# A change to a kernel

A Trainium2 kernel in raw Bass. Each change is traced through the code before it is run; then its result is given, and at the end why.

## The inputs

From the reference program:

~~~python
D_MODEL = 1024
BATCH = 1
SEQ = 256
DEPTH = 2
DEC_BATCH = 8
DEC_SEQ = 1
PAST_LEN = 2048
PAGE_SIZE = 128
S5_WIDTH = D_MODEL // 2
S5_GROUP = 16
S5_GROUPS = S5_WIDTH // S5_GROUP
S5_STATE = 64
GDN_HEAD_DIM = 128
GDN_WIDTH = D_MODEL // 2
GDN_HEADS = GDN_WIDTH // GDN_HEAD_DIM
GDN_CONV = 4
GDN_CHUNK = 64
QKV_WIDTH = 3 * GDN_WIDTH
D_FF = (7 * D_MODEL) // 2
N_EXPERTS = 8
TOP_K = 2
N_DENSE = (DEPTH + 1) // 2
N_MOE = DEPTH // 2
N_MOD = 6
NORM_EPS = 1e-6
L2_EPS = 1e-6
IN_SIZES = (S5_WIDTH, QKV_WIDTH, GDN_WIDTH, GDN_HEADS, GDN_HEADS, D_MODEL, D_MODEL)
IN_COLS = S5_WIDTH + QKV_WIDTH + GDN_WIDTH + 2 * GDN_HEADS + 2 * D_MODEL
kernel_name = 'hybrid_s5_gdn_adaln_moe_step'
~~~

The reference program's inputs, by name, type and shape:

~~~text
x_prompt: float32 [1, 256, 1024]
x_sample: float32 [8, 1, 1024]
c_prompt: float32 [1, 1024]
c_sample: float32 [8, 1024]
state_s5_re: float32 [2, 8, 32, 64]
state_s5_im: float32 [2, 8, 32, 64]
state_gdn: float32 [2, 8, 4, 128, 128]
state_conv: float32 [2, 8, 3, 1536]
g_mix: float32 [2, 1024]
g_ffn: float32 [2, 1024]
g_final: float32 [1024]
w_ada: float32 [2, 1024, 6144]
b_ada: float32 [2, 6144]
w_in: float32 [2, 1024, 4616]
s5_lambda_re: float32 [2, 32, 64]
s5_lambda_im: float32 [2, 32, 64]
s5_log_dt: float32 [2, 32]
s5_b_re: float32 [2, 32, 64, 16]
s5_b_im: float32 [2, 32, 64, 16]
s5_c_re: float32 [2, 32, 16, 64]
s5_c_im: float32 [2, 32, 16, 64]
s5_d: float32 [2, 512]
w_s5_glu: float32 [2, 512, 2048]
gdn_conv_w: float32 [2, 4, 1536]
gdn_a_log: float32 [2, 4]
gdn_dt_bias: float32 [2, 4]
gdn_norm_w: float32 [2, 128]
w_gdn_out: float32 [2, 512, 1024]
w_out: float32 [2, 1024, 1024]
w_ffn_gate_up: float32 [1, 1024, 7168]
w_ffn_down: float32 [1, 3584, 1024]
w_router: float32 [1, 1024, 8]
b_router: float32 [1, 8]
w_exp_gate_up: float32 [1, 8, 1024, 7168]
w_exp_down: float32 [1, 8, 3584, 1024]
~~~

## The kernel

This version passes the check below. Parts that the changes do not touch are left out, as marked.

~~~python
import math
from contextlib import ExitStack
import numpy as np
import concourse.bass as bass
from concourse import mybir
ALU = mybir.AluOpType
ACT = mybir.ActivationFunctionType
AX = mybir.AxisListType
F32 = mybir.dt.float32
F32R = mybir.dt.float32r
I32 = mybir.dt.int32
P = 128
D = 1024
SEQ = 256
NB = 8
N = SEQ + NB
KD = D // P
DEPTH = 2
S5W = D // 2
G5, C5, ST = 32, 16, 64
UT = S5W // P
JT = G5 * ST // P
HD = 128
NH = 4
QT = 3 * NH
TAPS = 4
HALF = SEQ // 2
NC = SEQ // HALF
FF = 7 * D // 2
FT = FF // P
NE = 8
CAP = 128
PASSES = -(-N // CAP)
# ... lines 34 to 38 left out
ADA_S = KD * 2
S5_STEPS = JT
ADA_IN = ([(0, 1), (0, 2), (1, 0)], [(1, 1), (1, 2)])
# ... lines 42 to 47 left out
CH = 512
NCH = FF // CH
COLS = {}
# ... lines 51 to 63 stand in the diff
            return ctx.enter_context(nc.sbuf_tensor(name, shape, dt))
        sems = {}
        def sem(name):
            if name not in sems:
                sems[name] = ctx.enter_context(nc.semaphore(name))
            return sems[name]
        xT = sb("xT", [P, KD, N])
        hT = sb("hT", [P, KD, N])
        slab = sb("slab", [P, QT * (3 + N) + QT * N])
        raw = slab[:, 0:QT * (3 + N)].rearrange("p (a b) -> p a b", b=3 + N)
        cv = slab[:, QT * (3 + N):].rearrange("p (a b) -> p a b", b=N)
        arena = sb("arena", [P, 2 * FT * N])
        ring = sb("ring", [P, RING, SLOT * P])
# ... lines 77 to 82 stand in the diff
        ones = sb("ones", [P, P])
        cT = sb("cT", [P, KD, 32])
        mods = sb("mods", [P, DEPTH, ADA_T, 1 + NB])
        whi = sb("whi", [P, SPL, SLOT * P], F32R)
        wlo = sb("wlo", [P, SPL, SLOT * P], F32R)
        s5s = sb("s5s", [P, DEPTH, JT, 2, NB])
# ... lines 89 to 92 left out
        cvo = sb("cvo", [P, QT, 1 + NB, 3])
        rstd = sb("rstd", [P, N])
        tmp = sb("tmp", [P, 2, N])
        ssb = tmp[:, 1, :]
        sm = sb("sm", [P, 19, JT])
# ... lines 98 to 103 stand in the diff
        ktk = sb("ktk", [NH * NB, P])
        ini = sb("ini", [P, 4])
        rt = sb("rt", [P, 3, NE])
# ... lines 107 to 110 left out
        bank = [ctx.enter_context(nc.psum_tensor(f"bank{b}", [P, 512], F32)) for b in range(8)]
        where = lambda t: nc.lookup_mls(t).memorylocations[0].addr
        arena_at, slab_at = where(arena), where(slab)
        def over(name, shape, base, at, dt=F32R):
# ... lines 115 to 117 left out
        uT, zs = over("uT", [P, UT, N], where(whi), behind, F32), over("zs", [P, NH, N], where(whi), behind + UT * N, F32)
        ident, upper, strict, blk, blkT = (masks[:, i, :] for i in range(5))
        def ar(at, *shape):
            n = int(np.prod(shape))
            v = arena[:, at:at + n]
            if len(shape) == 2:
                return v.rearrange("p (a b) -> p a b", b=shape[1])
            if len(shape) == 3:
                return v.rearrange("p (a b c) -> p a b c", b=shape[1], c=shape[2])
            return v
# ... lines 128 to 137 stand in the diff
        onrm = hT[:, 0:NH, :]
        mats = {}
# ... lines 140 to 152 left out
        PAIR = 2 * CAP
# ... lines 154 to 163 left out
        iota = ar(at_e + 4 * CH + D + N + 3 * PAIR + 3 * CAP, PASSES * CAP)
        def col(l, name, i=0, w=None):
            at, width = COLS[name]
            return cols[:, l, at + i:at + i + (width - i if w is None else w)]
# ... lines 168 to 171 left out
        def open_bank(pe, name, readers=1):
            b = len(order) % ROT
            if reads[b]:
                pe.wait_ge(free[b], reads[b])
            reads[b] += readers
            group[name] = (b, len(order) // ROT + 1, reads[b])
            order.append(name)
            return bank[b]
        def filled(eng, name):
            b, n, _ = group[name]
            eng.wait_ge(full[b], n)
            return bank[b]
        def gives(ins, name):
            ins.then_inc(free[group[name][0]], 1)
# ... lines 186 to 188 left out
        def taken(eng, name):
            b, _, n = group[name]
            eng.wait_ge(free[b], n)
# ... lines 192 to 219 left out
        def takes(eng, ins, name):
            gives(ins, name)
            b, _, n = group[name]
            eng.wait_ge(free[b], n)
# ... lines 224 to 253 left out
            return [c for c in range(NCH) if m == KD * (c + 1) + SPL - 1]
        def turned_after(m):
# ... lines 256 to 267 stand in the diff
        def _(pe):
            def rms(tag):
                ps = open_bank(pe, ("rms",) + tag)
# ... lines 271 to 276 left out
            def close(ins, name):
                ins.then_inc(full[group[name][0]], 1)
            def project(name, rhs, kt, readers=1):
                ps = open_bank(pe, name, readers)
                for k in range(kt):
                    ins = mm(pe, ps[:, 0:N], rhs(k), k == 0, k == kt - 1)
                close(ins, name)
            def tok_logits(name, w):
                ps = open_bank(pe, name)
                for g in range(3):
                    m = P if g < 2 else NB
                    for k in range(KD):
# ... lines 289 to 301 stand in the diff
                    ins = fn(ps[:, h * P:(h + 1) * P], h)
                close(ins, name)
            def one(a, b):
                return lambda o, h: pe.matmul(o, a(h), b(h), start=True, stop=True)
            rounds = {"n": 0, "slots": 0}
            def ada_slots(n):
                for _ in range(n):
                    at = rounds["slots"] % ADA_S
                    if at == 0 and rounds["n"]:
                        pe.wait_ge(sem("ada_copied"), rounds["n"])
                    first = True
                    for jj in range(2):
                        j = 2 * (at % 2) + jj
                        w = [weights(pe) for _ in range(4)][0]
                        i = (stream.pos if stream.blk else stream.pos - 1) % RING
                        ins = pe.matmul(bank[7][32 * j:32 * j + 32, :], cT[:, at // 2, :],
                                        ring[:, i, 512 * jj:512 * jj + 512], start=at // 2 == 0, stop=at // 2 == KD - 1,
                                        tile_position=(0, 32 * j))
                        if first and stream.owed:
                            ins.then_inc(used, 1)
                        first, stream.owed = False, True
                    rounds["slots"] += 1
                    if at == ADA_S - 1:
                        ins.then_inc(sem("ada_full"), 1)
                        rounds["n"] += 1
            def ada_turn(l, rd):
                pe.wait_ge(sem("ada_copied"), rounds["n"])
                name = ("adt", l, rd)
                ps = open_bank(pe, name)
                for t in range(4):
                    ins = pe.transpose(ps[:, t * P:(t + 1) * P], adas[:, t * P:(t + 1) * P], ident)
                close(ins, name)
            def mixer(l):
                if l == 0:
                    pe.wait_ge(sem("cs_done"), 1)
                    ada_slots(ADA_S)
                    pe.wait_ge(ld["masks"], 16)
# ... lines 339 to 345 left out
                project(("in", l, 0), h_tile, KD)
                for m in range(1, UT):
                    project(("in", l, m), lambda k: hT[:, k, :], KD)
# ... lines 349 to 376 stand in the diff
                    if u < 2 * KD:
                        project(("in", l, UT + S5_STEPS + u), lambda k: hT[:, k, :], KD)
                    else:
                        m = u - 2 * KD
                        if m == 0:
                            pe.wait_ge(sem("gelu_done"), UT * (l + 1))
# ... lines 383 to 405 left out
                def merged_tile(k):
                    pe.wait_ge(sem("merged"), KD * l + k + 1)
                    return hT[:, k, :]
                project(("wo", l, 0), merged_tile, KD)
                for m in range(1, KD):
# ... lines 411 to 426 stand in the diff
                    return lambda h: cv[:, h, P * c:P * c + P]
                def k(c):
# ... lines 429 to 448 left out
                at = lambda n, c: (lambda h: mats[n][c][:, h, :])
# ... lines 450 to 557 left out
            def dense():
                drained()
                BODY = 4 * RING
                with pe.Fori(0, UP_S // BODY) as it:
                    for s in range(BODY):
                        f, half = s // 2, s % 2
# ... lines 564 to 715 left out
        def _(sp):
            def segment(n0, n1, before, gone, each):
                def load(n, at=None):
                    sp.dma_start(ring[:, n % RING, :], w_in[n if at is None else at]).then_inc(landed[n % RING], 16)
# ... lines 720 to 759 left out
            sp.dma_start(y_out, hT[:, :, :]).then_inc(sem("y_out"), 16)
            sp.wait_ge(sem("y_out"), 16)
        @block.scalar
        def _(act):
            act.wait_ge(sem("c_zero"), 1)
            act.dma_start(cT[:, :, 0:1 + NB], c_in).then_inc(ld["c"], 16)
            act.dma_start(xT[:, :, :], x_in).then_inc(ld["x"], 16)
            act.dma_start(cols[:, :, :], cols_in).then_inc(ld["cols"], 16)
            act.dma_start(masks[:, :, :], masks_in).then_inc(ld["masks"], 16)
# ... lines 769 to 774 stand in the diff
            act.dma_start(wr[:, :, :], wr_in).then_inc(ld["wr"], 16)
            act.wait_ge(ld["c"], 16)
            act.activation(cT[:, :, :], cT[:, :, :], ACT.Silu).then_inc(sem("cs_done"), 1)
            act.wait_ge(ld["x"], 16)
            def squares(done=None, n=0):
                for k in range(KD):
                    if done:
                        act.wait_ge(sem(done), n + k + 1)
# ... lines 783 to 786 left out
            def shift(l, at, n):
                for k in range(KD):
                    act.wait_ge(sem("h_scaled"), KD * n + k + 1)
                    act.activation(hT[:, k, 0:SEQ], hT[:, k, 0:SEQ], ACT.Identity,
                                   bias=mods[:, l, at + k, 0:1]).then_inc(sem("h_act"), 1)
            def ada_copy(n):
# ... lines 793 to 795 left out
                act.activation(adas[:, :], bank[7][:, :], ACT.Copy).then_inc(sem("ada_copied"), 1)
# ... lines 797 to 807 left out
            def mixer(l):
# ... lines 809 to 816 left out
                act.wait_ge(ld["cols"], 16)
                for m in range(UT + S5_STEPS):
# ... lines 819 to 826 left out
                    else:
                        ins = act.activation(zs[:, m - UT - QT, :], ps, ACT.Silu)
                    gives(ins, name)
                    if UT <= m < UT + QT:
# ... lines 831 to 836 stand in the diff
                    act.wait_ge(sem("conv_done"), l + 1)
                    v = cv[:, NH * i:NH * i + NH, :]
                    then(act, act.activation(v, v, ACT.Silu), "cv_silu")
                for i in range(UT):
                    if i == UT - 1:
                        fill(0)
                    act.wait_ge(sem("y_sum"), UT * l + i + 1)
                    act.activation(uT[:, i, :], uT[:, i, :], ACT.Gelu_apprx_tanh).then_inc(sem("gelu_done"), 1)
# ... lines 845 to 848 left out
                act.activation(gd[:, 3, 0:NH], col(l, "a_log"), ACT.Exp).then_inc(sem("a_ln"), 1)
# ... lines 850 to 901 left out
                act.dma_start(s0, gdn_in[l]).then_inc(sem("s0_in"), 16)
# ... lines 903 to 911 left out
            def high(r, land, m, count):
                act.wait_ge(landed[r], land)
                act.wait_ge(sem("spl_used"), count)
                act.activation(whi[:, m % SPL, :], ring[:, r, :], ACT.Copy).then_inc(sem("hi_done"), 1)
# ... lines 916 to 923 left out
            for half in range(2):
                i = slice(4 * half, 4 * half + 4)
                act.wait_ge(sem("h_act"), KD + 4 * (half + 1))
                act.activation(hh[:, i, :], hT[:, i, :], ACT.Copy).then_inc(sem("hh_done"), 1)
# ... lines 928 to 933 stand in the diff
                act.wait_ge(sem("act_done"), it * (BODY // 2) + (f + 1))
                act.activation(sg[:, f % 2, :], bank[2 * (f % 2)][:, 0:N], ACT.Silu).then_inc(sem("silu_done"), 1)
                act.wait_ge(sem("act_done"), it * (BODY // 2) + (f + 2))
                act.activation(ahi[:, bass.ds(it * (BODY // 2) + f, 1), :], sg[:, f % 2:f % 2 + 1, :],
                               ACT.Copy).then_inc(sem("ah_done"), 1)
# ... lines 939 to 957 left out
            act.dma_start(iota, iota_in).then_inc(ld["iota"], 16)
# ... lines 959 to 969 left out
            class Experts:
                def gathered(self, i, pg):
                    act.wait_ge(sem("gather_full"), pg * 4 + (i + 1))
                    act.activation(gh[:, 2 * i:2 * i + 2, :], both(bank[2 * (i % 2)]),
                                   ACT.Copy).then_inc(sem("gh_done"), 1)
                def rows(self, g):
                    act.wait_ge(sem("ywt_done"), g + 1)
                    for half in range(2):
                        act.wait_ge(sem("ye_full"), g * 2 + (half + 1))
# ... lines 979 to 1010 left out
        def _(v):
            def d(ins):
                then(v, ins, "v")
            def bc(ap, shape):
                return ap.broadcast_to(shape)
# ... lines 1016 to 1037 left out
            def c_(i):
                return sm[:, i, :]
            def tt(o, a, b, op):
                d(v.tensor_tensor(o, a, b, op))
# ... lines 1042 to 1062 left out
            def ada_mod(l, rd):
                name = ("adt", l, rd)
                ps = filled(v, name)[:, :].rearrange("p (t j x) -> p j t x", t=4, j=4)[:, :, :, 0:1 + NB]
                o = mods[:, l, 16 * rd:16 * rd + 16, :].rearrange("p (j t) b -> p j t b", t=4)
                b = col(l, "b_ada", 16 * rd, 16).rearrange("p (j t) -> p j t", t=4)
                takes(v, v.tensor_tensor(o, ps, bc(b[:, :, :, None], [P, 4, 4, 1 + NB]), ALU.add), name)
            dt, mag, th, k, r, co, si = (c_(i) for i in range(7))
# ... lines 1070 to 1075 left out
            def s5_rotation(l):
# ... lines 1077 to 1097 left out
                v.tensor_copy(c_(11), co).then_inc(sem("rot_done"), 1)
            def s5_gain(l):
# ... lines 1100 to 1117 left out
                W = [P, JT, 32]
                krb, kib = bc(kr[:, :, None], W), bc(ki[:, :, None], W)
                cr, ci, o, o2 = cpk[:, :, 0, :], cpk[:, :, 1, :], ckk[:, :, 0, :], ckk[:, :, 1, :]
                scr = sx[:, :, :].rearrange("p a b -> p (a b)").rearrange("p (a b) -> p a b", b=32)
                tt(o, cr, krb, ALU.mult)
                tt(scr, ci, kib, ALU.mult)
                tt(o, o, scr, ALU.subtract)
                tt(o2, cr, kib, ALU.mult)
                tt(scr, ci, krb, ALU.mult)
# ... lines 1127 to 1142 stand in the diff
                tt(e, br, A[2], ALU.mult)
                tt(a, a, e, ALU.add)
                tt(e, bi, A[3], ALU.mult)
                tt(a, a, e, ALU.subtract)
                tt(b, sr, A[1], ALU.mult)
                tt(e, si, A[0], ALU.mult)
                tt(b, b, e, ALU.add)
                tt(e, br, A[3], ALU.mult)
                tt(b, b, e, ALU.add)
                takes(v, v.tensor_tensor(e, bi, A[2], ALU.mult), name)
                tt(si, b, e, ALU.add)
                v.tensor_copy(sr, a).then_inc(sem("s_smp"), 1)
                v.wait_ge(sem("s_smp"), l + 1)
# ... lines 1156 to 1187 stand in the diff
                tt(o[:, :, 0], fr, c_(16), ALU.mult)
                tt(o[:, :, 0], o[:, :, 0], e, ALU.subtract)
                tt(e, fi, c_(16), ALU.mult)
                tt(o[:, :, 1], fr, c_(17), ALU.mult)
                v.tensor_tensor(o[:, :, 1], o[:, :, 1], e, ALU.add).then_inc(sem("s5o_done"), 1)
            def conv_tile(l, i):
# ... lines 1194 to 1196 left out
                v.wait_ge(sem("tap_done"), QT * l + i + 1)
                for t in range(1, TAPS):
                    d(v.scalar_tensor_tensor(o, raw[:, i, t:t + SEQ], w(t), o, ALU.mult, ALU.add))
            def conv_samples(l):
                W = [P, QT, NB]
# ... lines 1202 to 1212 left out
                if l:
                    v.wait_ge(sem("cv_out"), 16)
                d(v.tensor_copy(cvo[:, :, 0, :], raw[:, :, SEQ:SEQ + 3]))
                d(v.tensor_copy(cvo[:, :, 1:1 + NB, 0:2], conv0[:, l, :, :, 1:3]))
                v.tensor_copy(cvo[:, :, 1:1 + NB, 2], raw[:, :, 3 + SEQ:3 + N]).then_inc(sem("cvo_done"), 1)
                v.wait_ge(sem("cvo_done"), l + 1)
# ... lines 1219 to 1253 left out
            def gdn(l, fill):
# ... lines 1255 to 1340 left out
            def gdn_samples(l, fill):
                hb = NH * NB
                W = [NB, NH, NB]
# ... lines 1344 to 1367 left out
                v.tensor_tensor(oT[:, :, SEQ:N], r(o), r(t), ALU.add).then_inc(sem("os_done"), 1)
# ... lines 1369 to 1373 left out
                v.tensor_copy(ini[:, 3:4], eg[:, 0:1]).then_inc(sem("vm_done"), 1)
# ... lines 1375 to 1380 left out
            def gdn_output(l, fill):
# ... lines 1382 to 1385 left out
                v.tensor_copy(ini[:, 3:4], onrm[:, 0, 0:1]).then_inc(sem("on_ss"), 1)
# ... lines 1387 to 1401 left out
            def mixer(l):
# ... lines 1403 to 1405 left out
                if l == 0:
                    v.wait_ge(ld["cols"], 16)
                    v.wait_ge(ld["x"], 16)
                    s5_decay(0)
                    s5_rotation(0)
# ... lines 1411 to 1428 stand in the diff
                s5_output(l, UT - 1)
                s5_last(l)
                v.tensor_copy(ini[:, 3:4], s5o[:, 0, 0, 0:1]).then_inc(sem("s5_free"), 1)
# ... lines 1432 to 1437 left out
                v.tensor_copy(ini[:, 3:4], s_pr[:, 0, 0:1]).then_inc(sem("sp_done"), 1)
# ... lines 1439 to 1441 left out
                for m in range(KD):
                    name = ("go", l, m)
                    takes(v, v.tensor_tensor(hT[:, m, :], gates[:, KD + m, :], filled(v, name)[:, 0:N], ALU.mult), name)
                    v.tensor_tensor(hT[:, m, :], hT[:, m, :], gates[:, m, :], ALU.add).then_inc(sem("merged"), 1)
# ... lines 1446 to 1450 left out
            def residual(src, at, done, mod, tiles=range(KD)):
                for m in tiles:
# ... lines 1453 to 1459 left out
                    v.tensor_copy(ini[:, 3:4], mod[:, at + m, 0:1]).then_inc(sem(done), 1)
            def s5_output(l, i):
# ... lines 1462 to 1465 left out
                v.tensor_copy(ini[:, 3:4], uT[:, i, 0:1]).then_inc(sem("y_sum"), 1)
            def route():
# ... lines 1468 to 1477 left out
                br = col(1, "b_router")
# ... lines 1479 to 1481 left out
                W = [P, 3, NE, NE]
# ... lines 1483 to 1612 left out
            def dense_tile(it, f):
# ... lines 1614 to 1618 left out
                v.tensor_tensor(alo[:, i, :], sg[:, f % 2:f % 2 + 1, :], ahi[:, i, :].bitcast(F32),
                                ALU.subtract).then_inc(sem("al_done"), 1)
# ... lines 1621 to 1629 left out
            done = 0
# ... lines 1631 to 1652 left out
            v.tensor_copy(ini[:, 3:4], ssb[:, 0:1]).then_inc(sem("ss_done"), 1)
# ... lines 1654 to 1656 left out
                v.scalar_tensor_tensor(hT[:, k, :], xT[:, k, :], col(0, "g_final", k, 1), rstd[:, :],
                                       ALU.mult, ALU.mult).then_inc(sem("y_done"), 1)
        @block.gpsimd
        def _(pool):
            pool.memset(cT[:, :, :], 0.0).then_inc(sem("c_zero"), 1)
            def p(ins):
# ... lines 1663 to 1671 stand in the diff
                while n < HALF:
                    W = [P, JT, n]
                    c, s = cosT[:, :, 0:n], sinT[:, :, 0, 0:n]
                    co, so, x = cosT[:, :, n:2 * n], sinT[:, :, 0, n:2 * n], sinT[:, :, 1, n:2 * n]
                    cb, sbb = cd[:, :, None].broadcast_to(W), sd[:, :, None].broadcast_to(W)
                    p(pool.tensor_tensor(co, c, cb, ALU.mult))
                    p(pool.tensor_tensor(x, s, sbb, ALU.mult))
                    p(pool.tensor_tensor(co, co, x, ALU.subtract))
# ... lines 1680 to 1714 stand in the diff
                pool.dma_start(gdnp_out[l], s_pr).then_inc(sem("sp_out"), 16)
# ... lines 1716 to 1735 left out
def _fm(a):
    r, f = a.shape
    return a.T.reshape(f // P, P, r).transpose(1, 0, 2)
def _const():
# ... lines 1740 to 1747 left out
    masks = np.stack([m[n] for n in MASKS], axis=1).astype(np.float32)
    iota = np.broadcast_to(np.arange(PASSES * CAP, dtype=np.float32), (P, PASSES * CAP)).copy()
    sel = np.broadcast_to((np.arange(NE)[None, :] < np.arange(NE)[:, None]).astype(np.float32), (P, NE, NE)).copy()
    return masks, iota, sel
def layouts(i):
# ... lines 1753 to 1755 left out
    masks, iota, sel = _const()
    feat = lambda v: v.reshape(-1, P).T
    row = lambda v: np.broadcast_to(v[None, :], (P, v.shape[0]))
    cols = []
    for l in L:
        dt = np.repeat(i["s5_log_dt"][l], ST)
        parts = dict(g_mix=feat(i["g_mix"][l]), g_ffn=feat(i["g_ffn"][l]), b_ada=feat(i["b_ada"][l]),
# ... lines 1763 to 1781 stand in the diff
    ab = S5W + 3 * NH * HD + NH * HD
    wab = np.stack([i["w_in"][l][:, ab:ab + 2 * NH].reshape(KD, P, 2 * NH).transpose(1, 0, 2) for l in L], axis=1)
# ... lines 1784 to 1787 left out
    parts = [ada(0, 0)]
    for l in L:
        w = i["w_in"][l]
        w = _slots(_flat(_blocks(np.concatenate([w[:, :ab], w[:, ab + 2 * NH:]], axis=1))))
        glu = _slots(_pairs(i["w_s5_glu"][l]))
# ... lines 1793 to 1800 stand in the diff
    for e in range(NE):
# ... lines 1802 to 1808 stand in the diff
def kernel(**inputs):
    import concourse.bacc as bacc
# ... lines 1811 to 1822 left out
    s5 = r["out_s5"].transpose(0, 3, 4, 2, 1).reshape(DEPTH, 2, 1 + NB, G5, ST)
# ... lines 1824 to 1828 left out
    return tuple(np.ascontiguousarray(a) for a in out)
~~~

## The check

Each version is built for the chip and then run in the instruction-level simulator with its race detector on. The run must end, and the outputs must be finite and agree with the reference within bounds. A version can fail by a data race, a semaphore race, a deadlock, NaN or inf, wrong values, a read of memory that it has not written, or a refusal by the build. The simulator fills memory that was never written with NaN and refuses most reads of bytes that still belong to an earlier tile.

## Change 1, to the kernel above

~~~diff
--- before.py
+++ after.py
@@ -51,13 +51,13 @@
 _at = 0
 for _n, _w in (("g_mix", KD), ("g_ffn", KD), ("b_ada", ADA_T), ("s5_d", UT), ("conv_w", TAPS * QT), ("gdn_w", 1),
                ("lam_re", JT), ("lam_im", JT), ("log_dt", JT), ("a_log", NH), ("dt_bias", NH), ("g_final", KD),
-               ("b_router", NE)):
+               ("b_router", NE), ("quad", 4)):
     COLS[_n] = (_at, _w)
     _at += _w
 NCOL = _at
 MASKS = ["ident", "upper", "strict", "blk", "blkT", "lev0", "lev1", "lev2"]
 BASE = 16
-def trunk_program(nc, x_in, c_in, cols_in, masks_in, iota_in, sel_in, bpk_in, cpk_in, s5s_in, gdn_in, conv_in,
+def trunk_program(nc, x_in, c_in, cols_in, masks_in, iota_in, sel_in, bpk_in, cpk_in, bt_in, s5s_in, gdn_in, conv_in,
                   wab_in, wr_in, w_in, y_out, s5_out, gdnp_out, gdns_out, conv_out):
     with ExitStack() as ctx:
         def sb(name, shape, dt=F32):
@@ -77,6 +77,7 @@
         bpk = sb("bpk", [P, UT, 2, P])
         cpk = sb("cpk", [P, JT, 2, 32])
         ckk = sb("ckk", [P, JT, 2, 32])
+        bt = sb("bt", [P, JT, 2, 32])
         cols = sb("cols", [P, DEPTH, NCOL])
         masks = sb("masks", [P, len(MASKS), P])
         selw = sb("selw", [P, NE, NE])
@@ -98,6 +99,7 @@
         pw = sb("pw", [P, 7, JT])
         smi = sb("smi", [P, JT], I32)
         sx = sb("sx", [P, 4, JT * NB])
+        mu = sx[:, 3, :]
         gd = sb("gd", [P, 12, 3 * NH])
         dg = sb("dg", [NB, 2, NH, NB])
         rowb = sb("rowb", [P, 2, NH * NB])
@@ -128,10 +130,15 @@
         B1 = 1024
         cosT = ar(0, JT, HALF)
         sinT = ar(2 * B1, JT, 2, HALF)
-        st = ar(6 * B1, 8, 2, SEQ)
-        wrot = ar(10 * B1, 2, SEQ)
-        rrot = [ar(10 * B1 + 512, 2, SEQ), ar(11 * B1, 2, SEQ)]
-        prot = ar(11 * B1 + 512, 2, SEQ)
+        STW = HALF + 4
+        st = ar(6 * B1, 8, 2, STW)
+        at_r = 6 * B1 + 16 * STW
+        quad4 = lambda at: arena[:, at:at + 512].rearrange("p (j c t) -> p j c t", j=2, c=2)
+        wrot, rrot, prot = quad4(at_r), [quad4(at_r + 512), quad4(at_r + 1024)], quad4(at_r + 1536)
+        kbd = ar(at_r + 2048, UT, P)
+        abt = ar(at_r + 2560, JT, 2, 32)
+        abk = arena[:, 12 * B1:13 * B1].rearrange("p (u c s) -> p u c s", u=UT, c=2)
+        cka = ar(13 * B1, JT, 2, 32)
         sq = ar(6 * B1, KD, N)
         xsq = cv[:, 0:KD, :]
         nrm = ar(0, KD, N)
@@ -256,12 +263,12 @@
             return [c for c in range(NCH) if m == KD * (c + 1) + TURN + SPL]
         UNITS = [4, 1, 4, 2, 2] + [0] * 7 + [1] * 3 + [0] * 4 + [1, 2, 2, 3]
         assert sum(UNITS) == 3 * KD
-        Y_AFTER = [6, 10, 14]
+        Y_AFTER = [7, 11, 15]
         def units(step):
             return range(sum(UNITS[:step]), sum(UNITS[:step + 1]))
         def ada_ends(l):
             n = len(ADA_IN[l])
-            return [-(-ADA_S * (i + 1) // n) - 1 for i in range(n)]
+            return [2 * -(-ADA_S * (i + 1) // (2 * n)) - 1 for i in range(n)]
         def count_rms(tag):
             return {("mix", 0): 1, ("ffn", 0): 2, ("mix", 1): 3, ("ffn", 1): 4, ("end", 0): 5}[tag]
         @block.tensor
@@ -289,13 +296,41 @@
                         ins = pe.matmul(ps[0:m, 8 * g:8 * g + 8], hT[:, k, P * g:P * g + m], w[:, k, :],
                                         start=k == 0, stop=k == KD - 1)
                 close(ins, name)
-            def bu(l, j):
-                ps = open_bank(pe, ("bu", l, j))
-                a = 32 * (j % 4)
-                for c in range(2):
-                    ins = pe.matmul(ps[:, c * SEQ:(c + 1) * SEQ], bpk[a:a + 32, j // 4, c, :],
-                                    uT[a:a + 32, j // 4, 0:SEQ], start=True, stop=True)
-                close(ins, ("bu", l, j))
+            def bu(l, i):
+                ps = [open_bank(pe, ("bu", l, 2 * i + h)) for h in range(2)]
+                for slot in range(2):
+                    if slot:
+                        pe.wait_ge(sem("bu_half"), 2 * (UT * l + i + 1))
+                    for c in range(2):
+                        for odd, w in ((0, abk), (1, bpk)):
+                            for h in range(2):
+                                a = 32 * (2 * slot + h)
+                                o = (2 * slot + c) * HALF
+                                ins = pe.matmul(ps[h][:, o:o + HALF], w[a:a + 32, i, c, :],
+                                                uT[a:a + 32, i, odd:SEQ:2], start=odd == 0, stop=odd == 1)
+                                if c and odd:
+                                    if slot:
+                                        close(ins, ("bu", l, 2 * i + h))
+                                    else:
+                                        ins.then_inc(sem("bu_half"), 1)
+            def powers(l):
+                pe.wait_ge(sem("ab_done"), l + 1)
+                for half in range(2):
+                    ps = open_bank(pe, ("abt", l, half))
+                    for i in range(2):
+                        for c in range(2):
+                            for a in range(4):
+                                o = (2 * i + c) * P
+                                ins = pe.matmul(ps[32 * a:32 * a + 32, o:o + P], abt[:, 8 * half + 4 * i + a, c, :], ident,
+                                                start=True, stop=True)
+                    close(ins, ("abt", l, half))
+                ps = open_bank(pe, ("k0", l))
+                for i in range(UT):
+                    for c in range(2):
+                        for a in range(4):
+                            ins = pe.matmul(ps[32 * a:32 * a + 32, 32 * i:32 * i + 32], bt[:, 4 * i + a, c, :],
+                                            ckk[:, 4 * i + a, c, :], start=c == 0, stop=c == 1)
+                close(ins, ("k0", l))
             def batch4(name, fn, readers=1):
                 ps = open_bank(pe, name, readers)
                 for h in range(NH):
@@ -349,28 +384,29 @@
                 if l == 0:
                     pe.wait_ge(ld["wab"], 16)
                 tok_logits(("ab", l), wab[:, l])
+                powers(l)
                 pe.wait_ge(sem("b_in"), 16 * (l + 1))
                 for m in range(UT):
                     taken(pe, ("in", l, m))
+                pe.wait_ge(sem("mu_done"), l + 1)
                 ps = open_bank(pe, ("bus", l))
-                for a in range(4):
-                    if a:
-                        pe.wait_ge(sem("bus_rows"), 3 * l + a)
-                    for j in range(a, JT, 4):
-                        for c in range(2):
-                            o = NB * (2 * j + c)
-                            ins = pe.matmul(ps[:, o:o + NB], bpk[32 * a:32 * a + 32, j // 4, c, :],
-                                            uT[32 * a:32 * a + 32, j // 4, SEQ:N], start=True, stop=True)
-                    if a < 3:
-                        ins.then_inc(sem("bus_rows"), 1)
+                for i in range(UT):
+                    for c in range(2):
+                        o = 32 * (2 * i + c)
+                        ins = pe.matmul(ps[:, o:o + 32], bpk[:, i, c, :], mu[:, 32 * i:32 * i + 32],
+                                        start=True, stop=True)
                 close(ins, ("bus", l))
                 ends = ada_ends(l)
-                for j in range(S5_STEPS):
-                    project(("in", l, UT + j), lambda k: hT[:, k, :], KD)
-                    bu(l, j)
-                    ada_slots(len(ends))
-                    if j - 1 in ends:
-                        ada_turn(*ADA_IN[l][ends.index(j - 1)])
+                for j in range(1, S5_STEPS, 2):
+                    if j % 4 == 1:
+                        if j == 1:
+                            taken(pe, ("abt", l, 1))
+                        bu(l, j // 4)
+                    for m in (j - 1, j):
+                        project(("in", l, UT + m), lambda k: hT[:, k, :], KD)
+                    ada_slots(2 * len(ends))
+                    if j - 2 in ends:
+                        ada_turn(*ADA_IN[l][ends.index(j - 2)])
                     if j in Y_AFTER:
                         s5_y(l, Y_AFTER.index(j))
                 def unit(u):
@@ -411,16 +447,27 @@
                     project(("wo", l, m), lambda k: hT[:, k, :], KD)
                 stream.owed = False
             def s5_y(l, i):
-                pe.wait_ge(sem("s_back"), JT * l + 4 * i + 4)
+                pe.wait_ge(sem("s_back"), JT // 2 * l + 2 * i + 2)
                 pe.wait_ge(sem("s_smp"), l + 1)
+                pe.wait_ge(sem("kbd_done"), l + 1)
+                pe.wait_ge(sem("cka_done"), l + 1)
                 ps = open_bank(pe, ("y", l, i))
-                for jj in range(4):
-                    j = 4 * i + jj
-                    o = ps[32 * jj:32 * jj + 32, :]
-                    for c in range(2):
-                        pe.matmul(o[:, 0:SEQ], ckk[:, j, c, :], st[:, j % 8, c, :], start=c == 0, stop=c == 1)
-                    for c in range(2):
-                        ins = pe.matmul(o[:, SEQ:N], cpk[:, j, c, :], s5s[:, l, j, c, :], start=c == 0, stop=c == 1)
+                pe.matmul(ps[:, 0:SEQ:2], kbd[:, i, :], uT[:, i, 0:SEQ:2], start=True, stop=False)
+                for c in range(2):
+                    for jj in range(4):
+                        j = 4 * i + jj
+                        pe.matmul(ps[32 * jj:32 * jj + 32, 0:SEQ:2], cka[:, j, c, :], st[:, j % 8, c, 0:HALF],
+                                  start=False, stop=c == 1)
+                for c in range(2):
+                    for jj in range(4):
+                        j = 4 * i + jj
+                        pe.matmul(ps[32 * jj:32 * jj + 32, 1:SEQ:2], ckk[:, j, c, :], st[:, j % 8, c, 1:1 + HALF],
+                                  start=c == 0, stop=c == 1)
+                for c in range(2):
+                    for jj in range(4):
+                        j = 4 * i + jj
+                        ins = pe.matmul(ps[32 * jj:32 * jj + 32, SEQ:N], cpk[:, j, c, :], s5s[:, l, j, c, :],
+                                        start=c == 0, stop=c == 1)
                 close(ins, ("y", l, i))
             def gdn(l, fill):
                 def q(c):
@@ -769,6 +816,7 @@
             act.dma_start(wab[:, :, :, :], wab_in).then_inc(ld["wab"], 16)
             act.dma_start(bpk[:, :, :, :], bpk_in[0]).then_inc(sem("b_in"), 16)
             act.dma_start(cpk[:, :, :, :], cpk_in[0]).then_inc(sem("c5_in"), 16)
+            act.dma_start(bt[:, :, :, :], bt_in[0]).then_inc(sem("bt_in"), 16)
             act.dma_start(s5s[:, :, :, :, :], s5s_in).then_inc(ld["s5s"], 16)
             act.dma_start(conv0[:, :, :, :, :], conv_in).then_inc(ld["conv0"], 16)
             act.dma_start(selw[:, :, :], sel_in).then_inc(ld["sel"], 16)
@@ -831,6 +879,12 @@
                         taken(act, name)
                         act.activation(cv[:, m - UT, 0:SEQ], raw[:, m - UT, 0:SEQ], ACT.Copy,
                                        scale=col(l, "conv_w", m - UT, 1)).then_inc(sem("tap_done"), 1)
+                    if m == UT - 1:
+                        for half in range(2):
+                            name = ("abt", l, half)
+                            gives(act.activation(abk[:, 2 * half:2 * half + 2, :, :],
+                                                 filled(act, name)[:, :].rearrange("p (u c s) -> p u c s", u=2, c=2),
+                                                 ACT.Copy), name)
                     if m >= UT and m - UT in ada_ends(l):
                         ada_copy(ADAS.index(ADA_IN[l][ada_ends(l).index(m - UT)]) + 1)
                 for i in range(3):
@@ -928,6 +982,7 @@
             filled(act, ("y", 0, UT - 1))
             act.dma_start(bpk[:, :, :, :], bpk_in[1]).then_inc(sem("b_in"), 16)
             act.dma_start(cpk[:, :, :, :], cpk_in[1]).then_inc(sem("c5_in"), 16)
+            act.dma_start(bt[:, :, :, :], bt_in[1]).then_inc(sem("bt_in"), 16)
             BODY = 4 * RING
             def dense_tile(it, f):
                 act.wait_ge(sem("up_full"), it * (BODY // 2) + (f + 1))
@@ -1127,16 +1182,48 @@
                 tt(o2, o2, scr, ALU.add)
                 ts(o2, o2, -1.0, None, ALU.mult)
                 ts(ci, ci, -1.0, None, ALU.mult)
+                tt(c_(0), mag, mag, ALU.mult)
+            def turned_by(o, x, yn, l, done):
+                W = [P, JT, 32]
+                are, aim = (bc(c_(i)[:, :, None], W) for i in (12, 13))
+                scr = wrot.rearrange("p j c t -> p (j c t)").rearrange("p (a b) -> p a b", b=32)
+                tt(o[:, :, 0, :], x, are, ALU.mult)
+                tt(scr, yn, aim, ALU.mult)
+                tt(o[:, :, 0, :], o[:, :, 0, :], scr, ALU.subtract if done == "ab_done" else ALU.add)
+                tt(o[:, :, 1, :], yn, are, ALU.mult)
+                tt(scr, x, aim, ALU.mult)
+                v.tensor_tensor(o[:, :, 1, :], o[:, :, 1, :], scr,
+                                ALU.add if done == "ab_done" else ALU.subtract).then_inc(sem(done), 1)
+            def s5_step_in(l):
+                v.wait_ge(sem("bt_in"), 16 * (l + 1))
+                turned_by(abt, bt[:, :, 0, :], bt[:, :, 1, :], l, "ab_done")
+            def s5_step_out(l):
+                v.wait_ge(sem("ab_done"), l + 1)
+                turned_by(cka, ckk[:, :, 0, :], ckk[:, :, 1, :], l, "cka_done")
+            def s5_direct(l):
+                name = ("k0", l)
+                ps = filled(v, name)[:, 0:UT * 32].rearrange("p (u s) -> p u s", u=UT)
+                W = [P, UT, 4, 32]
+                takes(v, v.tensor_tensor(kbd.rearrange("p u (a s) -> p u a s", a=4), bc(ps[:, :, None, :], W),
+                                         bc(col(l, "quad")[:, None, :, None], W), ALU.mult), name)
+                v.tensor_copy(ini[:, 3:4], kbd[:, 0, 0:1]).then_inc(sem("kbd_done"), 1)
+            def s5_masked(l):
+                for m in range(UT):
+                    taken(v, ("in", l, m))
+                v.tensor_tensor(mu.rearrange("p (u a b) -> p u a b", a=4, b=NB),
+                                bc(uT[:, :, None, SEQ:N], [P, UT, 4, NB]),
+                                bc(col(l, "quad")[:, None, :, None], [P, UT, 4, NB]), ALU.mult).then_inc(sem("mu_done"), 1)
             def s5_samples(l):
                 name = ("bus", l)
-                ps = filled(v, name)[:, 0:2 * JT * NB].rearrange("p (j c b) -> p j c b", c=2, b=NB)
+                ps = filled(v, name)[:, 0:2 * JT * NB].rearrange("p (u c a b) -> p u c a b", c=2, a=4, b=NB)
                 if l == 0:
                     v.wait_ge(ld["s5s"], 16)
-                W = [P, JT, NB]
-                a, b, e = (sx[:, i, :].rearrange("p (j b) -> p j b", b=NB) for i in range(3))
-                A = [bc(c_(i)[:, :, None], W) for i in (12, 13, 16, 17)]
-                sr, si = s5s[:, l, :, 0, :], s5s[:, l, :, 1, :]
-                br, bi = ps[:, :, 0, :], ps[:, :, 1, :]
+                W = [P, UT, 4, NB]
+                quads = lambda t: t.rearrange("p (u a) b -> p u a b", a=4)
+                a, b, e = (sx[:, i, :].rearrange("p (u a b) -> p u a b", a=4, b=NB) for i in range(3))
+                A = [bc(c_(i).rearrange("p (u a) -> p u a", a=4)[:, :, :, None], W) for i in (12, 13, 16, 17)]
+                sr, si = quads(s5s[:, l, :, 0, :]), quads(s5s[:, l, :, 1, :])
+                br, bi = ps[:, :, 0], ps[:, :, 1]
                 tt(a, sr, A[0], ALU.mult)
                 tt(e, si, A[1], ALU.mult)
                 tt(a, a, e, ALU.subtract)
@@ -1156,32 +1243,25 @@
                 if l:
                     v.wait_ge(sem("s5_out"), 16)
                 d(v.tensor_copy(s5o[:, :, :, 1:1 + NB], s5s[:, l]))
-            def s5_tile(l, j):
-                name = ("bu", l, j)
-                ps = filled(v, name)[:, :].rearrange("p (c f t) -> p c f t", c=2, f=2)
+            def s5_pair(l, b):
+                name = ("bu", l, b)
+                ps = filled(v, name)[:, :].rearrange("p (j c t) -> p j c t", j=2, c=2)
+                j0 = 4 * (b // 2) + b % 2
                 V = [P, 2, 2, HALF]
-                cb = bc(cosT[:, j, None, None, :], V)
-                sbn = bc(sinT[:, j, :, None, :], V)
-                w4 = wrot.rearrange("p c (f t) -> p c f t", f=2)
-                t4 = rrot[j % 2].rearrange("p c (f t) -> p c f t", f=2)
-                if j >= 2 or l:
-                    v.wait_ge(sem("s_back"), JT * l + j - 1)
-                tt(w4, ps, cb, ALU.mult)
-                takes(v, v.tensor_tensor(t4, ps[:, ::-1], sbn, ALU.mult), name)
-                tt(w4, w4, t4, ALU.add)
-                decay = bc(c_(1)[:, j:j + 1], [P, HALF])
-                for c in range(2):
-                    d(v.tensor_tensor_scan(t4[:, c, 0, :], decay, w4[:, c, 0, :], 0.0, ALU.mult, ALU.add))
-                last, start, turned = t4[:, :, 0, HALF - 1], ini[:, 0:2], ini[:, 2:4]
-                tt(start, last, bc(pw[:, 0, j:j + 1], [P, 2]), ALU.mult)
-                tt(turned, last[:, ::-1], pw[:, 1:3, j], ALU.mult)
-                tt(start, start, turned, ALU.add)
-                d(v.tensor_tensor_scan(t4[:, 0, 1, :], decay, w4[:, 0, 1, :], ini[:, 0:1], ALU.mult, ALU.add))
-                v.tensor_tensor_scan(t4[:, 1, 1, :], decay, w4[:, 1, 1, :], ini[:, 1:2],
-                                     ALU.mult, ALU.add).then_inc(sem("scanned"), 1)
-                v.wait_ge(sem("scanned"), JT * l + j + 1)
+                t4 = rrot[b % 2]
+                if b >= 2 or l:
+                    v.wait_ge(sem("s_back"), JT // 2 * l + b - 1)
+                tt(wrot, ps, bc(cosT[:, j0:j0 + 3:2, None, :], V), ALU.mult)
+                takes(v, v.tensor_tensor(t4, ps[:, :, ::-1], sinT[:, j0:j0 + 3:2], ALU.mult), name)
+                tt(wrot, wrot, t4, ALU.add)
+                for jj in range(2):
+                    decay = bc(c_(0)[:, j0 + 2 * jj:j0 + 2 * jj + 1], [P, HALF])
+                    for c in range(2):
+                        v.tensor_tensor_scan(t4[:, jj, c, :], decay, wrot[:, jj, c, :], 0.0,
+                                             ALU.mult, ALU.add).then_inc(sem("scanned"), 1)
+                v.wait_ge(sem("scanned"), 2 * JT * l + 4 * (b + 1))
             def s5_last(l):
-                v.wait_ge(sem("s_back"), JT * (l + 1))
+                v.wait_ge(sem("s_back"), JT // 2 * (l + 1))
                 fr, fi, e = pw[:, 5, :], pw[:, 6, :], sm[:, 18, :]
                 tt(e, fi, c_(17), ALU.mult)
                 o = s5o[:, :, :, 0]
@@ -1411,18 +1491,24 @@
                     s5_gain(0)
                     ada_mod(0, 0)
                 norm(l, "mix", "g_mix", 0)
+                s5_step_in(l)
+                s5_masked(l)
+                s5_step_out(l)
                 gate_logits(l)
+                s5_direct(l)
                 v.wait_ge(sem("tab_done"), l + 1)
-                s5_samples(l)
                 ends = ada_ends(l)
                 for j in range(S5_STEPS):
-                    s5_tile(l, j)
+                    if j % 4 < 2:
+                        s5_pair(l, 2 * (j // 4) + j % 4)
+                    if j == 1:
+                        s5_samples(l)
                     if j < QT:
                         conv_tile(l, j)
                     elif j == QT:
                         conv_samples(l)
-                    if j - 1 in ends:
-                        ada_mod(*ADA_IN[l][ends.index(j - 1)])
+                    if j % 2 and j - 2 in ends:
+                        ada_mod(*ADA_IN[l][ends.index(j - 2)])
                     if j in Y_AFTER:
                         s5_output(l, Y_AFTER.index(j))
                 ada_mod(*ADA_IN[l][-1])
@@ -1663,9 +1749,16 @@
                 then(pool, ins, "p")
             def tables(l):
                 pool.wait_ge(sem("rot_done"), l + 1)
-                cd, ms, sd, t1, t2 = (pw[:, i, :] for i in range(5))
+                cd, sd, t1, t2 = (pw[:, i, :] for i in range(4))
                 p(pool.tensor_copy(cd, sm[:, 5, :]))
                 p(pool.tensor_copy(sd, sm[:, 6, :]))
+                def double():
+                    p(pool.tensor_tensor(t1, cd, cd, ALU.mult))
+                    p(pool.tensor_tensor(t2, sd, sd, ALU.mult))
+                    p(pool.tensor_tensor(sd, sd, cd, ALU.mult))
+                    p(pool.tensor_tensor(cd, t1, t2, ALU.subtract))
+                    p(pool.tensor_scalar(sd, sd, 2.0, None, ALU.mult))
+                double()
                 p(pool.memset(cosT[:, :, 0:1], 1.0))
                 p(pool.memset(sinT[:, :, :, 0:1], 0.0))
                 n = 1
@@ -1680,35 +1773,29 @@
                     p(pool.tensor_tensor(so, s, cb, ALU.mult))
                     p(pool.tensor_tensor(x, c, sbb, ALU.mult))
                     p(pool.tensor_tensor(so, so, x, ALU.add))
-                    p(pool.tensor_tensor(t1, cd, cd, ALU.mult))
-                    p(pool.tensor_tensor(t2, sd, sd, ALU.mult))
-                    p(pool.tensor_tensor(sd, sd, cd, ALU.mult))
-                    p(pool.tensor_tensor(cd, t1, t2, ALU.subtract))
-                    p(pool.tensor_scalar(sd, sd, 2.0, None, ALU.mult))
                     n *= 2
-                p(pool.tensor_scalar(ms, sd, -1.0, None, ALU.mult))
+                    if n < HALF:
+                        double()
                 pool.tensor_scalar(sinT[:, :, 1, :], sinT[:, :, 0, :], -1.0, None, ALU.mult).then_inc(sem("tab_done"), 1)
             def layer(l):
                 if l:
                     pool.wait_ge(sem("x_ffn"), KD)
                 pool.memset(raw[:, :, 0:3], 0.0).then_inc(sem("pool_zero"), 1)
                 tables(l)
-                for j in range(JT):
-                    pool.wait_ge(sem("scanned"), JT * l + j + 1)
-                    if j >= 8:
-                        filled(pool, ("y", l, j // 4 - 2))
-                    V = [P, 2, 2, HALF]
-                    r4, s4, p4 = (t.rearrange("p c (f t) -> p c f t", f=2) for t in (rrot[j % 2], st[:, j % 8], prot))
-                    for c in range(2):
-                        cb = cosT[:, j, None, :].broadcast_to([P, 2, HALF])
-                        sb_ = sinT[:, j, c, None, :].broadcast_to([P, 2, HALF])
-                        p(pool.tensor_tensor(p4[:, c], r4[:, c], cb, ALU.mult))
-                        p(pool.tensor_tensor(s4[:, c], r4[:, 1 - c], sb_, ALU.mult))
-                    p(pool.tensor_tensor(st[:, j % 8], prot, st[:, j % 8], ALU.subtract))
-                    pool.tensor_copy(pw[:, 5:7, j], st[:, j % 8, :, SEQ - 1]).then_inc(sem("s_back"), 1)
-                    if j == QT + 1:
-                        pool.wait_ge(sem("cvo_done"), l + 1)
-                        pool.dma_start(conv_out[l], cvo[:, :, :, :]).then_inc(sem("cv_out"), 16)
+                p(pool.memset(st[:, :, :, 0:1], 0.0))
+                for b in range(JT // 2):
+                    pool.wait_ge(sem("scanned"), 2 * JT * l + 4 * (b + 1))
+                    if b >= 4:
+                        filled(pool, ("y", l, b // 2 - 2))
+                    j0 = 4 * (b // 2) + b % 2
+                    r4, s4 = rrot[b % 2], st[:, j0 % 8:j0 % 8 + 3:2, :, 1:1 + HALF]
+                    p(pool.tensor_tensor(prot, r4, cosT[:, j0:j0 + 3:2, None, :].broadcast_to([P, 2, 2, HALF]), ALU.mult))
+                    p(pool.tensor_tensor(s4, r4[:, :, ::-1], sinT[:, j0:j0 + 3:2], ALU.mult))
+                    p(pool.tensor_tensor(s4, prot, s4, ALU.subtract))
+                    pool.tensor_copy(pw[:, 5:7, j0:j0 + 3:2].rearrange("p c j -> p j c"),
+                                     s4[:, :, :, HALF - 1]).then_inc(sem("s_back"), 1)
+                pool.wait_ge(sem("cvo_done"), l + 1)
+                pool.dma_start(conv_out[l], cvo[:, :, :, :]).then_inc(sem("cv_out"), 16)
                 pool.wait_ge(sem("s5o_done"), l + 1)
                 pool.dma_start(s5_out[l], s5o[:, :, :, :]).then_inc(sem("s5_out"), 16)
                 pool.wait_ge(sem("sp_done"), l + 1)
@@ -1763,19 +1850,22 @@
                      s5_d=feat(i["s5_d"][l]), conv_w=feat(i["gdn_conv_w"][l].reshape(-1)),
                      gdn_w=i["gdn_norm_w"][l][:, None], lam_re=feat(i["s5_lambda_re"][l].reshape(-1)),
                      lam_im=feat(i["s5_lambda_im"][l].reshape(-1)), log_dt=feat(dt), a_log=row(i["gdn_a_log"][l]),
-                     dt_bias=row(i["gdn_dt_bias"][l]), g_final=feat(i["g_final"]), b_router=row(i["b_router"][0]))
+                     dt_bias=row(i["gdn_dt_bias"][l]), g_final=feat(i["g_final"]), b_router=row(i["b_router"][0]),
+                     quad=(np.arange(P)[:, None] // 32 == np.arange(4)).astype(np.float32))
         cols.append(np.concatenate([parts[n] for n in COLS], axis=1))
     cols = np.stack(cols, axis=1)
     bpk = np.zeros((DEPTH, UT, 4, 2, C5, 2, 2, ST), np.float32)
     cpk = np.zeros((DEPTH, 2, ST, JT, 2, 2, C5), np.float32)
+    bt = np.zeros((DEPTH, 2, ST, JT, 2, 2, C5), np.float32)
     for part, (bn, cn) in enumerate((("s5_b_re", "s5_c_re"), ("s5_b_im", "s5_c_im"))):
         b = i[bn].reshape(DEPTH, UT, 4, 2, ST, C5)
         cc = i[cn].reshape(DEPTH, JT, 2, C5, ST)
         for g in range(2):
             bpk[:, :, :, g, :, part, g, :] = b[:, :, :, g].transpose(0, 1, 2, 4, 3)
             cpk[:, g, :, :, part, g, :] = cc[:, :, g].transpose(0, 3, 1, 2)
+            bt[:, g, :, :, part, g, :] = i[bn].reshape(DEPTH, JT, 2, ST, C5)[:, :, g].transpose(0, 2, 1, 3)
     bpk = bpk.reshape(DEPTH, UT, P, 2, P).transpose(0, 2, 1, 3, 4)
-    cpk = cpk.reshape(DEPTH, P, JT, 2, 32)
+    cpk, bt = cpk.reshape(DEPTH, P, JT, 2, 32), bt.reshape(DEPTH, P, JT, 2, 32)
     s5 = np.stack([i["state_s5_re"], i["state_s5_im"]], axis=1).reshape(DEPTH, 2, NB, JT, P).transpose(4, 0, 3, 1, 2)
     gdn = i["state_gdn"].transpose(0, 3, 2, 1, 4).reshape(DEPTH, P, NH * NB, P)
     conv = i["state_conv"].reshape(DEPTH, NB, 3, QT, P).transpose(4, 0, 3, 1, 2)
@@ -1793,8 +1883,8 @@
         rounds = np.concatenate([ada(*a) for a in ADA_IN[l]], axis=0)
         n = len(ADA_IN[l])
         parts.append(w[:UT])
-        for j in range(S5_STEPS):
-            parts += [w[UT + j:UT + j + 1], rounds[n * j:n * j + n]]
+        for j in range(0, S5_STEPS, 2):
+            parts += [w[UT + j:UT + j + 2], rounds[n * j:n * j + 2 * n]]
         parts += [w[UT + S5_STEPS:], glu, _slots(_flat(_blocks(i["w_gdn_out"][l]))), _slots(_flat(_blocks(i["w_out"][l])))]
         if l == 0:
             parts += [_slots(_pairs(i["w_ffn_gate_up"][0])), _slots(_flat(_blocks(i["w_ffn_down"][0])))]
@@ -1802,7 +1892,7 @@
         parts += [i["w_exp_gate_up"][0, e].reshape(KD, P, 2, NCH, CH).transpose(3, 0, 1, 2, 4).reshape(UP_S, P, 2 * CH),
                   i["w_exp_down"][0, e].reshape(DOWN_S, P, D)]
     w = np.concatenate(parts, axis=0)
-    return dict(x=_fm(x), c=_fm(c), cols=cols, masks=masks, iota=iota, sel=sel, bpk=bpk, cpk=cpk, s5s=s5, gdn=gdn,
+    return dict(x=_fm(x), c=_fm(c), cols=cols, masks=masks, iota=iota, sel=sel, bpk=bpk, cpk=cpk, bt=bt, s5s=s5, gdn=gdn,
                 conv=conv, wab=wab, wr=wr, w=w)
 OUTS = {"y": (P, KD, N), "s5": (DEPTH, P, JT, 2, 1 + NB), "gdnp": (DEPTH, P, NH, P), "gdns": (DEPTH, P, NH * NB, P),
         "convo": (DEPTH, P, QT, 1 + NB, 3)}
~~~

### Trace

1. Hunks in order.
- COLS gains `quad` (4 columns) and there is a new input `bt_in`. New SBUF tensor `bt` [128,16,2,32]. `mu` names `sx[:, 3, :]`.
- Arena view `st` is narrowed, and `wrot`, `rrot`, `prot` are moved. `kbd`, `abt`, `abk`, `cka` are new.
- `Y_AFTER` becomes 7, 11, 15, and `ada_ends` is rounded to odd steps.
- PE: `bu` is per group of four tiles with two banks and `bu_half`. `powers` is new, `bus` uses a masked operand, and the step loop and `s5_y` are rewritten.
- ACT: `bt` DMAs for both layers, and an `abk` copy at m == 3.
- DVE: `turned_by`, `s5_direct`, `s5_masked`, `s5_pair`, a square of `mag` in `c_(0)`, and a changed mixer order.
- Pool: tables for the doubled angle, a memset of `st` column 0, eight back-rotations.
- Host: `quad`, `bt`, weight order.

2. Arena extents. `cosT` is 0..2048 and `sinT` 2048..6144. `st` is 8*2*132 = 2112, so 6144..8256. `wrot` starts at 8256, `rrot` at 8768 and 9280, `prot` at 9792, `kbd` at 10304..10816, `abt` to 11840, `abk` 12288..13312, `cka` 13312..14336. The arena has 2*28*264 = 14784. Nothing overlaps among these. `bt` adds 4096 bytes per partition. Other sizes are left out, so no SBUF total can be formed.

3. Is the algebra right? The state at odd times is s(2m+1) = A²s(2m-1) + AB u(2m) + B u(2m+1). `bu` multiplies `abk` with `uT[..., 0:SEQ:2]` and `bpk` with `1:SEQ:2`. `turned_by` for `abt` gives re*are - im*aim and im*are + re*aim. For `cka`, `yn` is the negated imaginary part: x*are + yn*aim, then yn*are - x*aim, which is the real and minus imaginary part of C'A. Even outputs take `st[..., 0:HALF]` (s(2m-1), column 0 zero) plus `kbd` times u(2m). Odd outputs take `1:1+HALF`. The algebra closes.

4. Rotation. Pool calls `double()` before n = 1, so the table holds cos(2mθ); it doubles again for n = 2..64. The decay is `c_(0)` = mag². Forward: re*cos + im*sin, im*cos - re*sin. Back: `prot` minus reversed times `sinT`, giving re*cos - im*sin and im*cos + re*sin. The last element is s(255), copied to `pw[:, 5:7, ...]`. Whether a left-out line overwrites `c_(0)` is not visible. In the printed lines, row 0 is `dt`, and the square is the last operation of `s5_gain`.

5. `bu` layout. Pair b = 2i+h in slot s holds tile j = 4i+2s+h, at columns (2s+c)*128. `s5_pair` uses j0 = 4*(b//2)+b%2 and j0+2: b=0 gives 0,2; b=3 gives 5,7; b=7 gives 13,15 (`13:16:2`). It matches. Rows are 32*(2s+h).

6. Do different row tiles write one bank at once? Slot 0 writes bank h from row tile h, slot 1 from tile 2+h. Between them stands `pe.wait_ge(sem("bu_half"), 2 * (UT * l + i + 1))`. Increments are two per call: i=0 gives 2, layer 1 i=3 gives 16. The Trainium skill's PSUM page says two row tiles in one bank collide; this wait separates them. The two tiles within a slot have separate banks.

7. Written bits. In each bank of `bu`: start for c=0, accumulate, then start for c=1, whose bit clearing keeps the finished data. In `s5_y`, the `kbd` product starts all four quadrants, `cka` products add for c=0 and 1, then odd columns start per quadrant, then samples. No group is reopened after another start in its quadrant. `k0` runs c=0 then c=1 for each i in each quadrant, also complete before the next start.

8. `powers`: `abt[:, j, c, :]` transposed through `ident` lands at rows 32a, columns (2i+c)*128, the layout ACT reads as (u c s). `k0` sums both parts into rows 32a, columns 32i. `s5_direct` spreads them with `quad` to a block diagonal, so lhsT rows are inputs and columns outputs. `bt` on the host has indices D, g, state, tile, part, g, channel, matching `cpk`. The call site is left out; the dict order bpk, cpk, bt, s5s equals the parameter order.

9. First reads. `bt` is waited for by DVE (`bt_in`) and reaches PE through `ab_done`. `ckk` precedes that on DVE. `abk`: ACT copies both halves, then PE does `taken(pe, ("abt", l, 1))` before `bu`. `kbd` and `cka` have their own waits in `s5_y`. `mu` has `mu_done`, and DVE waits for `in` 0..3 before reading `uT`. Layer 1 `bt` is loaded after `filled(act, ("y", 0, UT - 1))`, which follows `k0` and, through `ab_done`, DVE's reads.

10. Samples. `bus` writes 32*(2i+c) columns over (a b); DVE reads (u c a b). The mask selects rows of quadrant a, so each product equals the old tile product. `mu` is row 3 of `sx`, and `s5_samples` writes rows 0..2 only.

11. Pool slots. Layer base counts of `scanned` are 64 per layer: 16 tiles times 2 components, wait `2*JT*l + 4*(b+1)`, last 32 in layer 0 and 64 in layer 1. So the per-layer count is 32, not 64. b=4 writes slots 0,2 after y 0; b=5 slots 1,3; b=6,7 after y 1. `rrot[b % 2]` is reused after `s_back` = 8l+b-1, which covers b-2. `s5_y(i)` waits 8l+2i+2, exactly pairs 2i and 2i+1.

12. Deadlock? ACT releases `in` 3 before waiting for `abt`; PE `powers` needs `ab_done`, DVE's first step after norm. DVE `s5_masked` needs only ACT. `gate_logits` needs a bank closed before `powers`. PE j=1 closes pairs 0 and 1, then `in` 4 and 5. DVE takes pair 0, conv 0, pair 1, samples, conv 1. Bank `bus` is free before `bu(1)` at j=5 needs more. y 0 at j=7 needs pairs 0,1 and `s_smp`, all earlier on DVE. j=15: y 2 needs pairs 4,5 (DVE j=8,9). No cycle shows.

13. Ada. n=3: ends 5, 11, 15, with slots done 18, 36, 48 against 16, 32, 48. n=2: ends 7, 15, with 16 and 32. At j=5 slot 17 waits `ada_copied`; ACT copies after `in` 9, already projected. Turns at j=7 and 13 precede y in both PE and DVE. The host order of two blocks then 2n rounds matches consumption.

14. The Pool memset `st[:, :, :, 0:1]` now comes before any `scanned` wait. `sq` is the same 6144..8256. Could norm squares still be there? In layer 0 Pool has waited only `rot_done`, which DVE gives before norm. If mix squares used `sq`, this would be a race. The lines choosing `sq` or `xsq` (in `cv`) are left out. For layer 1, squares start on residual tiles while the dense product may still use the arena, which favours `xsq` for the mix norm. Likewise `nrm` at 0 cannot be a mix buffer beside Pool's `cosT` writes. Nothing printed proves a conflict.

15. Moved conv output: Pool waits `cvo_done` after the loop; DVE's layer 1 wait on `cv_out` comes later. Whether gates or GDN matrices touch 12288..14336 before y 3 is left out too.

16. Weighing: counts, layouts, bank order and algebra all close. The riskiest new access is the `st` column memset against `sq`, with unseen lines deciding; the layer 1 reasoning points to `xsq`. Next is unseen use of the upper arena. For the row tiles, the `bu_half` wait closes the question. The forecast is a pass, with a data race as the main alternative.

Verdict before the run: it passes the check (chance of passing: 70 in 100).

### Result

The version passed the check.

## Why change 1 passed

A near version failed with a data race:

~~~text
PsumBankConflict: PSUM bank conflict (core 0): PE WRITE(bank4) and the earlier PE WRITE(bank4) both use PSUM bank 4, partitions 0-31, and nothing orders them: the earlier instruction is PE instruction #179 and engine PE is only synchronized with PE instructions through #132. PSUM collision: two Tensor Engine matmuls from different row tiles (stationary operands at SBUF partitions 0 and 64, tiling mode 32x128) write the same PSUM bank quadrant (partitions 0-127 and 0-127) without ordering. The PE array runs different row tiles of one tiling mode concurrently; on trn2 this is NRT error 1004 (PSUM_COLLISION) at 4 or more fp32 columns per matmul and silently wrong sums at 1-2 columns.
[cut]
~~~

From that version to this one:

~~~diff
--- before.py
+++ after.py
@@ -300,4 +300,6 @@
                 ps = [open_bank(pe, ("bu", l, 2 * i + h)) for h in range(2)]
                 for slot in range(2):
+                    if slot:
+                        pe.wait_ge(sem("bu_half"), 2 * (UT * l + i + 1))
                     for c in range(2):
                         for odd, w in ((0, abk), (1, bpk)):
@@ -307,6 +309,9 @@
                                 ins = pe.matmul(ps[h][:, o:o + HALF], w[a:a + 32, i, c, :],
                                                 uT[a:a + 32, i, odd:SEQ:2], start=odd == 0, stop=odd == 1)
-                                if slot and c and odd:
-                                    close(ins, ("bu", l, 2 * i + h))
+                                if c and odd:
+                                    if slot:
+                                        close(ins, ("bu", l, 2 * i + h))
+                                    else:
+                                        ins.then_inc(sem("bu_half"), 1)
             def powers(l):
                 pe.wait_ge(sem("ab_done"), l + 1)
~~~

`bu` writes each of its two PSUM banks from two row tiles. With `a = 32 * (2 * slot + h)`, bank `ps[0]` is written from partitions 0–31 in slot 0 and 64–95 in slot 1. Bank `ps[1]` is written from 32–63 and then 96–127.

The PSUM page and the message agree on the rule that decides this. Different row tiles of one tiling mode may run at once on the PE array, and they must not write the same bank quadrant unordered, even in different columns. Issue order on PE is not enough.

The line that keeps it right is `pe.wait_ge(sem("bu_half"), 2 * (UT * l + i + 1))`. It is fed by `ins.then_inc(sem("bu_half"), 1)` on the last slot 0 matmul of each bank, two increments per call. The targets run from 2 (l=0, i=0) to 16 (l=1, i=3), so each asks for every increment issued so far. The tensor engine page says matmuls complete in program order, so these last ones cover the earlier slot 0 writes.

The near version lacks exactly this wait and increment. Its message names bank 4 and stationary operands at partitions 0 and 64, in mode 32x128. That matches `ps[0]` in slot 0 against slot 1 of one call; the call itself is not named, so it is likely rather than certain. The simulator pass settles nothing about the chip, where this kernel was not run.

The trace in hindsight. The forecast was right. Step 6 decided it: it named the row-tile hazard and the `bu_half` wait that closes it, with correct targets 2 and 16.

Step 11 is false where it says "64 per layer: 16 tiles times 2 components". The product is 32, `2*JT*l` gives 32, and the same step then corrects itself.

Step 14 (`sq` or `xsq`) and step 15 (other users of the upper arena) rested on left-out lines. Step 14 leaned on a guess about the mix norm. The simulator run settles both as no reported race in this version, without showing which lines order them. Step 4's doubt about a left-out overwrite of `c_(0)` is settled as no wrong value beyond the bounds.

To carry over. When matmuls on 32-row slices are regrouped so that one PSUM bank quadrant receives outputs from different row tiles of one tiling mode, check for a semaphore wait on the last matmul of the earlier tile or an explicit drain between them, even where the columns are disjoint and all the writers are on PE.
